# A change to a kernel

A Trainium2 kernel in raw Bass. Each change is traced through the code before it is run; then its result is given, and at the end why.

## The inputs

From the reference program:

~~~python
D_MODEL = 1024
BATCH = 1
SEQ = 128
DEPTH = 4
DEC_BATCH = 1
DEC_SEQ = 256
PAST_LEN = 128
GRID_W = 64
N_MIXERS = 3
N_GDN = (DEPTH + 2) // 3
N_GQA = (DEPTH + 1) // 3
N_MLA = DEPTH // 3
GDN_HEADS = 8
GDN_DK = 128
GDN_DV = 128
GDN_CONV = 5
GDN_CHUNK = 64
GDN_QKV = GDN_HEADS * (2 * GDN_DK + GDN_DV)
GDN_IN = GDN_QKV + GDN_HEADS * GDN_DV + 4 * GDN_HEADS
DT_MIN = 0.001
DT_MAX = 0.1
GQA_HEADS = 8
GQA_KV_HEADS = 2
GQA_GROUP = GQA_HEADS // GQA_KV_HEADS
GQA_HEAD_DIM = 128
GQA_IN = (GQA_HEADS + 2 * GQA_KV_HEADS) * GQA_HEAD_DIM
MLA_HEADS = 8
MLA_Q_LORA = 512
MLA_KV_LORA = 256
MLA_NOPE = 128
MLA_ROPE = 64
MLA_V = 128
MLA_IN = MLA_Q_LORA + MLA_KV_LORA + MLA_ROPE
N_EXPERTS = 16
N_GROUPS = 4
EXPERTS_PER_GROUP = N_EXPERTS // N_GROUPS
GROUP_SCORE_TOPK = 2
TOP_K = 2
D_EXPERT = 256
ROPE_THETA = 10000.0
Q_BLOCK = 128
ALPHA = (2 * DEPTH) ** 0.25
BETA_INIT = (8 * DEPTH) ** -0.25
NORM_EPS = 1e-6
kernel_name = "hybrid_flow_trunk_ctx_prefix_step"
~~~

The reference program's inputs, by name, type and shape:

~~~text
x_prompt: float32 [1, 128, 1024]
x_sample: float32 [1, 256, 1024]
state_gdn: float32 [1, 2, 2, 8, 128, 128]
cache_gqa_k: float32 [1, 1, 128, 2, 128]
cache_gqa_v: float32 [1, 1, 128, 2, 128]
cache_mla_ckv: float32 [1, 1, 128, 256]
cache_mla_krope: float32 [1, 1, 128, 64]
c: float32 [1, 1024]
c_ctx: float32 [1024]
w_ada: float32 [4, 1024, 6144]
b_ada: float32 [4, 6144]
ln_mix_g: float32 [4, 1024]
ln_mix_b: float32 [4, 1024]
ln_ffn_g: float32 [4, 1024]
ln_ffn_b: float32 [4, 1024]
gdn_w_in: float32 [2, 1024, 4128]
gdn_conv: float32 [2, 5, 3072]
gdn_a_log: float32 [2, 2, 8]
gdn_dt_bias: float32 [2, 2, 8]
gdn_norm_g: float32 [2, 128]
gdn_w_out: float32 [2, 1024, 1024]
gqa_w_in: float32 [1, 1024, 1536]
gqa_q_norm: float32 [1, 128]
gqa_k_norm: float32 [1, 128]
gqa_w_out: float32 [1, 1024, 1024]
mla_w_in: float32 [1, 1024, 832]
mla_q_norm: float32 [1, 512]
mla_kv_norm: float32 [1, 256]
mla_w_q_up: float32 [1, 512, 1536]
mla_w_kv_up: float32 [1, 256, 2048]
mla_w_out: float32 [1, 1024, 1024]
router_w: float32 [1024, 16]
router_b: float32 [16]
moe_w_gate: float32 [4, 16, 1024, 256]
moe_w_up: float32 [4, 16, 1024, 256]
moe_w_down: float32 [4, 16, 256, 1024]
~~~

## The kernel

This version passes the check below. Parts that the changes do not touch are left out, as marked.

~~~python
from collections import namedtuple
from contextlib import ExitStack
import numpy as np
import concourse.bass as bass
from concourse import mybir
F32 = mybir.dt.float32
F32R = mybir.dt.float32r
I32 = mybir.dt.int32
ALU = mybir.AluOpType
ACT = mybir.ActivationFunctionType
AX = mybir.AxisListType
P = 128
D = 1024
KT = D // P
CTX, LAT = 128, 256
T = CTX + LAT
TT = T // P
PAST = 128
NK = T + PAST
DEPTH = 4
KINDS = ["gdn", "gqa", "mla", "gdn"]
H = 8
# ... lines 23 to 26 left out
NE, NG, EPG = 16, 4, 4
# ... lines 28 to 31 left out
EPS = 1e-6
BIG = 1e30
RING = 8
UNIT = 2 * KT * P
ADA_UNITS = 6 * D * KT // UNIT
EXPERT = 3 * KT * DE
PARTS = EXPERT // UNIT
BLOCKS = 2 * NG
# ... lines 40 to 45 stand in the diff
OUT_UNITS = [UNIT] * 4
MIX_UNITS = {
    "gdn": [UNIT] * (2 * H) + OUT_UNITS,
    "gqa": [UNIT] * 6 + OUT_UNITS,
    "mla": [UNIT] * 3 + [KT * 64] + [4 * 2 * 192] * 4 + [UNIT] * 2 + OUT_UNITS,
}
MOE_STEPS = [("G", 0, m) for m in range(8)]
for _x in range(NE):
    _group, _turn = divmod(_x - 6, EPG)
# ... lines 55 to 78 left out
_open, _p = [], 0
# ... lines 80 to 98 left out
ADA_PLAN = [(("start", 0), 4), (("head", 0), 2 * H)]
# ... lines 100 to 103 left out
ADA_AT = {}
_q = 0
for _key, _n in ADA_PLAN:
    ADA_AT[_key] = _q
    _q += _n
assert _q == ADA_PAIRS
def gdn_order(l):
    order = [("w", 0, 0), ("w", 0, 1)]
    for h in range(H):
        for half in range(2):
            if h + 1 < H:
                order.append(("w", h + 1, half))
# ... lines 116 to 121 stand in the diff
        nonlocal u
        at[key] = u
        u += n
    stage(("start", 0), 2 * 4)
    for l, kind in enumerate(KINDS):
        ada = l < DEPTH - 1
# ... lines 128 to 137 stand in the diff
        stage(("out", l), len(OUT_UNITS))
        if ada:
            stage(("mid", l), 4)
        stage(("moe", l), PARTS * NE)
        if ada:
            stage(("tail", l), 4)
    return at, u
CONSTS = {}
CONST_COLS = 0
# ... lines 147 to 153 stand in the diff
PARAM_COLS = 0
for _name, _n in [("cond", KT * 2), ("b_ada", DEPTH * 48), ("ln_g", DEPTH * 2 * KT), ("ln_b", DEPTH * 2 * KT),
                  ("conv", 2 * H * 3 * TAPS), ("gdn_g", 2), ("gqa_q", 1), ("gqa_k", 1), ("mla_q", 4), ("mla_kv", 2),
                  ("router_w", KT * 32), ("router_b", NE), ("a_log", 2 * 16), ("dt_bias", 2 * 16),
                  ("w_ab", 2 * KT * 32)]:
    PARAMS[_name] = (PARAM_COLS, _n)
    PARAM_COLS += _n
def const_table():
    c = np.zeros((P, CONST_COLS), np.float32)
    def put(name, a):
        o, n = CONSTS[name]
        c[:a.shape[0], o:o + n] = a
# ... lines 166 to 181 left out
    for n in (P, P // 2):
# ... lines 183 to 187 left out
        full = np.zeros((n, P), np.float32)
# ... lines 189 to 200 left out
    put("iota", np.broadcast_to(np.concatenate([i, i + T], axis=1).astype(np.float32), (P, 2 * P)))
    base = np.array([T * g for g in range(NG)] + [T * g + P * b for g in range(NG) for b in (1, 2)], np.float32)[None]
    put("block_base", np.broadcast_to(base, (P, 12)))
    put("block_slot", base + np.arange(P)[:, None])
    put("first4", np.broadcast_to(np.arange(4, 0, -1.0)[None, :], (P, 4)))
# ... lines 206 to 211 stand in the diff
SLOT = [1, 0, 2]
Step = namedtuple("Step", "seg t half c0 bank first last before")
SCAN_STEPS = [(0, 0), (1, 0), (0, 1), (1, 1), (0, 2), (0, 3)]
def scan_plan():
    plan = {}
# ... lines 217 to 219 left out
        before = SCAN_STEPS.index((seg, k - 1)) if k else None
# ... lines 221 to 231 left out
INVERSE = {0: ("n", None, 0), 1: ("ndt", "nd", 1), 2: ("nd", "ndt", 2), 4: ("pb", "pa", 1), 5: ("pa", "pb", 2),
# ... lines 233 to 235 left out
INVERSE_COPY = {1: "pa", 2: "pb", 4: "nd", 5: "ndt", 7: "pa", 9: "pb", 10: "nd", 12: "pb", 13: "nd"}
class Chain:
    def __init__(self, eng, sem):
        self.eng, self.sem, self.base, self.n = eng, sem, 0, 0
    def step(self, ins):
        ins.then_inc(self.sem, 1)
        self.n += 1
    def wait(self):
        self.eng.wait_ge(self.sem, self.base + self.n)
# ... lines 245 to 251 left out
def trunk(nc, I, O):
    unit_at, n_units = unit_plan()
    with ExitStack() as ctx:
# ... lines 255 to 262 left out
        bufh = sb("bufh", [P, KT, T])
# ... lines 264 to 273 left out
        SCRATCH = 20600
        with nc.sbuf_tensor("bufo", [P, KT, T], F32) as bufo, nc.sbuf_tensor("scratch", [P, SCRATCH], F32) as scratch:
            pass
        ps = ctx.enter_context(nc.psum_tensor("ps", [P, 8, 512], F32))
        def C(name, rows=P):
            o, n = CONSTS[name]
            return con[0:rows, o:o + n]
        def R(name):
            o, n = PARAMS[name]
            return par[:, o:o + n]
# ... lines 284 to 299 left out
        ones, ident = C("ones"), C("ident")
# ... lines 301 to 336 left out
        a_p = c(2, T)
        a_pt = c(2, 3, P)
        a_st = c(2, 4)
        a_tmp = c(2, LAT)
        shared = c.at
        q_qkv = c(12, T)
# ... lines 343 to 348 stand in the diff
        m_sq = c(6, T)
        m_kr = c(T)
        m_ckv = c(2, NK)
        m_krall = c(NK)
# ... lines 353 to 376 left out
        ring_free = sem("ring_free")
        ada_zero, cond_ready, h_act, h_dve, ax_ready = sems("ada_zero cond_ready h_act h_dve ax_ready")
# ... lines 379 to 383 left out
        tile_mm, y_out = sems("tile_mm y_out")
# ... lines 385 to 401 left out
        (sc_mm, max_done, exp_done, p_done, pt_mm, pt_ev, pv_mm, oh_ev) = sems(
            "sc_mm max_done exp_done p_done pt_mm pt_ev pv_mm oh_ev")
# ... lines 404 to 410 left out
        X = moe_sems("x_")
        x_w = sem("x_w")
        tiles_at, n_tiles = {}, 0
        for l, kind in enumerate(KINDS):
# ... lines 415 to 420 left out
        def unit(u):
            return ring[:, u % RING, :]
        def landed(eng, u, turn=0):
            eng.wait_ge(ring_full[u % RING], turn * 16 + 16 * (u // RING + 1))
        def wait_h(eng, n, k):
            if k < H_ACT:
                eng.wait_ge(h_act, H_ACT * n + k + 1)
            else:
                eng.wait_ge(h_dve, (KT - H_ACT) * n + k - H_ACT + 1)
        def wait_all_h(eng, n):
            wait_h(eng, n, H_ACT - 1)
            wait_h(eng, n, KT - 1)
        def used(eng, u, shift=0):
            eng.wait_ge(ring_free, shift + (u + 1))
        def tile_done(eng, stage, l, n):
            if n % 2 == 0:
                eng.wait_ge(tile_mm, tiles_at[stage, l] + n // 2 + 1)
            else:
# ... lines 439 to 444 stand in the diff
            sp.dma_start(par[:, :], I["params"]).then_inc(params_in, 16)
            def load(src, u, cols=UNIT):
                if u >= RING:
                    used(sp, u - RING)
                sp.dma_start(unit(u)[:, 0:cols], src).then_inc(ring_full[u % RING], 16)
            def ada_stage(stage, l):
                for k in range(2 * dict(ADA_PLAN)[stage, l]):
                    load(I["w_ada"][2 * ADA_AT[stage, l] + k], unit_at[stage, l] + k)
            ada_stage("start", 0)
            for l, kind in enumerate(KINDS):
                u0, uo = unit_at["mix", l], unit_at["out", l]
                if kind == "gdn":
                    order = gdn_order(l)
                    for n, (what, h, k) in enumerate(order):
                        if what == "w":
                            load(I["gdn_w_in"][li_of[l] * 2 * H + 2 * h + k], u0 + n)
                        else:
                            load(I["w_ada"][2 * ADA_AT["head", l] + 4 * h + k], u0 + n)
# ... lines 463 to 471 stand in the diff
                    for k in range(3):
                        load(I["mla_w_in"][k], u0 + k)
                    load(I["mla_w_kr"], u0 + 3, KT * 64)
                    ada_stage("mixer", l)
# ... lines 476 to 486 left out
                u0 = unit_at["moe", l]
# ... lines 488 to 497 left out
        def _(pe):
            mm = nc.tensor.matmul
            def ada_unit(q, u, x, part=None, turn=0):
                if part != 1:
                    landed(pe, u, turn)
                    if x == 0 and not (isinstance(q, int) and q == 0):
                        pe.wait_ge(mod_ready, q)
                w = unit(u).rearrange("p (k c) -> p k c", k=KT)
                for turn_of in range(2) if part is None else (part,):
                    for group in range(4):
                        kt = 2 * group + turn_of
                        last = mm(ps[32 * group:32 * group + 2, 7, 2 * P * x:2 * P * x + 2 * P], silc[:, kt, :],
                                  w[:, kt, :], start=(turn_of == 0), stop=(turn_of == 1))
                if part != 0:
                    last.then_inc(ring_free, 1)
            def ada_turn(q):
                pe.wait_ge(ada_row_ready, q + 1)
                for m in range(4):
                    last = mm(ps[:, 7, 2 * m:2 * m + 2], ada_row[:, P * m:P * m + P], C("ada_sum"),
                              start=True, stop=True)
# ... lines 518 to 524 stand in the diff
                    if t % 2 == 0:
                        landed(pe, u0 + t // 2)
                    w = unit(u0 + t // 2).rearrange("p (m k c) -> p m k c", m=2, k=KT)
                    wait_bank(t)
                    for kt in range(KT):
                        if stage == "in" and t == 0:
                            wait_h(pe, 2 * l, kt)
                        last = mm(ps[:, banks[t % len(banks)], 0:T], w[:, t % 2, kt, :], rhs[:, kt, :],
                                  start=(kt == 0), stop=(kt == KT - 1))
                    last.then_inc(tile_mm if t % 2 == 0 else ring_free, 1)
# ... lines 535 to 833 left out
            def attention(l, heads, first_head, scores, values, pairs={}):
                a0 = att_at[l] + TT * first_head
                units = [(h, qt) for h in heads for qt in range(TT)]
                def score(n):
                    h, qt = units[n]
                    nk = P if qt == 0 else T
                    k0 = 0 if qt == 0 else P
                    if a0 + n >= 2:
                        pe.wait_ge(exp_done, a0 + n - 1)
                    scores(ps[:, n % 2, 0:nk], h, slice(P * qt, P * qt + P), slice(k0, k0 + nk)).then_inc(sc_mm, 1)
                score(0)
                for n, (h, qt) in enumerate(units):
# ... lines 846 to 851 left out
                    tiles = [0] if qt == 0 else [1, 2, 3]
                    pe.wait_ge(p_done, a0 + n + 1)
                    if a0 + n >= 2:
                        pe.wait_ge(pt_ev, a0 + n - 1)
# ... lines 856 to 858 left out
                    last.then_inc(pt_mm, 1)
                    pe.wait_ge(pt_ev, a0 + n + 1)
                    hn = a0 // TT + n // TT
                    if qt == 0 and hn >= 2:
                        pe.wait_ge(oh_ev, hn - 1)
                    for m, kt in enumerate(tiles):
# ... lines 865 to 909 stand in the diff
                u = unit_at["mix", l] + 3
                landed(pe, u)
                w = unit(u)[:, 0:KT * 64].rearrange("p (k c) -> p k c", k=KT)
                pe.wait_ge(raw_ev, 12 + 5)
                for kt in range(KT):
                    last = mm(ps[0:64, 0, 0:T], w[:, kt, :], bufh[:, kt, :], start=(kt == 0), stop=(kt == KT - 1))
                last.then_inc(ring_free, 1)
                ada_pair("mixer", l, 0)
                for m, tiles in enumerate((range(4), range(4, 6))):
                    for n in tiles:
                        pe.wait_ge(at_sq, 10 + n + 1)
                        last = mm(ps[:, 2 + m, 0:T], ones, m_sq[:, n, :], start=(n == tiles[0]), stop=(n == tiles[-1]))
                    last.then_inc(at_nmm, 1)
                ada_turn(ADA_AT["mixer", l])
                ada_pair("mixer", l, 1)
# ... lines 925 to 931 stand in the diff
                ada_turn(ADA_AT["mixer", l] + 1)
                for half in range(2):
                    mla_half(l, half)
                project_out(l, oh_ev, 2 * H)
            def mla_half(l, half):
# ... lines 937 to 945 left out
                if half:
                    pe.wait_ge(oh_ev, H + 4)
# ... lines 948 to 984 left out
                def scores(out, h, q, keys):
                    mm(out, m_qn[:, h % 4, q], m_kn[:, h % 4, keys], start=True, stop=False)
                    return mm(out, m_qr[0:64, h % 4, q], m_krall[0:64, keys], start=False, stop=True)
# ... lines 988 to 1193 left out
            for l, kind in enumerate(KINDS):
                {"gdn": gdn, "gqa": gqa, "mla": mla}[kind](l)
                layer_norm(2 * l, bufh, bufo, lambda k: pe.wait_ge(r_ready, KT * l + k + 1),
                           ("mid", l) if l + 1 < DEPTH else None)
                moe(l)
                layer_norm(2 * l + 1, bufx, bufh, lambda k: pe.wait_ge(F["sc_ev"], KT * (NG * l + NG - 1) + k + 1),
# ... lines 1200 to 1203 left out
        def _(act):
            op = nc.scalar.activation
            a = Chain(act, chain_a)
            def copy(out, in_, **kw):
                return op(out, in_, ACT.Copy, **kw)
            def ada_copy(q, u, shift=0):
# ... lines 1210 to 1216 stand in the diff
                              bias=h_gb[:, n % 2, 1, k, seg:seg + 1])
                last.then_inc(h_act, 1)
            def first_modulated():
                for k in range(H_ACT):
                    for seg, cols in enumerate((CTXS, LATS)):
                        last = op(bufh[:, k, cols], bufx[:, k, cols], ACT.Identity, scale=mrow(0, 1, k, seg),
                                  bias=mrow(0, 0, k, seg))
                    last.then_inc(h_act, 1)
            def layer_norm(n, rbuf, sqbuf, stage=None):
                op(lnr[:, 7:8], C("eps"), ACT.Sqrt)
                act.wait_ge(mean_mm, n + 1)
                copy(lnt[:, 0, :], ps[:, 5, 0:T]).then_inc(mean_taken, 1)
                for q in range(4):
                    act.wait_ge(centred, 4 * n + q + 1)
                    op(sqbuf[:, 2 * q:2 * q + 2, :], rbuf[:, 2 * q:2 * q + 2, :], ACT.Square).then_inc(squared, 1)
# ... lines 1232 to 1234 left out
                copy(lnt[:, 1, :], ps[:, 5, 0:T]).then_inc(var_taken, 1)
                act.wait_ge(var_tok, n + 1)
                sums = ps[:, 2, 0:2 * TT].rearrange("p (t c) -> p t c", t=TT)
# ... lines 1238 to 1241 left out
                for k in range(H_ACT):
# ... lines 1243 to 1245 left out
                    else:
                        op(bufx[:, k, :], bufo[:, k, :], ACT.Identity, scale=ln_g[:, n, k:k + 1],
                           bias=ln_b[:, n, k:k + 1]).then_inc(h_act, 1)
# ... lines 1249 to 1263 left out
            def head_silu(l, n, m):
                nn = li_of[l] * H + n
                act.wait_ge(conv_done, nn * 3 + m + 1)
                dst = g_qkv2[:, n % 2, SLOT[m], :]
# ... lines 1268 to 1380 left out
            def scan(l, h):
                hh = li_of[l] * H + h
                n, more = h + 1, h + 1 < H
                def values(r):
                    for d in range(2):
# ... lines 1386 to 1388 left out
                        copy(g_v2[rows, s.seg, s.half, d, :], ps[rows, s.bank, P:2 * P],
                             scale=g_all[rows, 4, s.t, 8 * d + h:8 * d + h + 1]).then_inc(v_done, 1)
# ... lines 1391 to 1413 left out
            def attention(l, heads, first_head, scale, pairs={}):
                a0 = att_at[l] + TT * first_head
                units = [(h, qt) for h in heads for qt in range(TT)]
                def exps(n):
                    nk = P if units[n][1] == 0 else T
                    act.wait_ge(max_done, a0 + n + 1)
                    if a0 + n >= 2:
                        act.wait_ge(pt_mm, a0 + n - 1)
                    op(a_p[:, n % 2, 0:nk], ps[:, n % 2, 0:nk], ACT.Exp, scale=scale, bias=a_st[:, n % 2, 1:2],
                       accum_out=a_st[:, n % 2, 2:3]).then_inc(exp_done, 1)
                exps(0)
                for n, (h, qt) in enumerate(units):
                    if n + 1 < len(units):
                        exps(n + 1)
                    nk = 1 if qt == 0 else 3
                    act.wait_ge(pt_mm, a0 + n + 1)
                    if a0 + n >= 2:
                        act.wait_ge(pv_mm, a0 + n - 1)
                    copy(a_pt[:, n % 2, 0:nk, :].rearrange("p t c -> p (t c)"),
                         ps[:, 2 + n % 2, 0:P * nk]).then_inc(pt_ev, 1)
                    if qt == TT - 1:
                        act.wait_ge(pv_mm, a0 + n + 1)
# ... lines 1436 to 1464 stand in the diff
                    copy(m_c[:, t, :], ps[:, t % 2, 0:T]).then_inc(raw_ev, 1)
                    act.wait_ge(raw_ev, 12 + t + 1)
                    op(m_sq[:, t, :], m_c[:, t, :], ACT.Square).then_inc(at_sq, 1)
                used(act, unit_at["mix", l] + 3)
# ... lines 1469 to 1475 stand in the diff
                for half in range(2):
                    job = 0
                    ups = 13 * half
                    for k in range(2):
                        for hd in range(2):
                            for rows, dst in ((P, m_qn), (64, m_qr)):
# ... lines 1482 to 1486 left out
                                copy(dst[0:rows, 2 * k + hd, :], ps[0:rows, (job + 1) % 2, 0:T]).then_inc(up_ev, 1)
                                job += 1
                    for n in range(8):
# ... lines 1490 to 1494 left out
                        dst = m_kn[:, n, :] if n < 4 else m_v[:, n - 4, :]
                        copy(dst, ps[:, (job + 1) % 2, 0:512]).then_inc(up_ev, 1)
# ... lines 1497 to 1611 left out
        def _(dve):
# ... lines 1613 to 1615 left out
            def ada_add(q):
                dve.wait_ge(ada_tr, q + 1)
                at = q * 4
                if isinstance(q, int):
                    rows, bias = mod_pairs[:, q, :], b_pairs[:, 4 * q:4 * q + 4]
                else:
                    rows, bias = mod_pairs[:, q, :], b_pairs[:, bass.ds(at, 4)]
                tt_(rows.rearrange("p (m s) -> p m s", s=2), ps[:, 7, 0:8].rearrange("p (m s) -> p m s", s=2),
                    wide(bias, 2), ALU.add).then_inc(mod_ready, 1)
# ... lines 1625 to 1888 left out
            def attention(l, heads, first_head, scale, pairs={}):
                a0 = att_at[l] + TT * first_head
                units = [(h, qt) for h in heads for qt in range(TT)]
                def maximum(n):
                    nk = P if units[n][1] == 0 else T
                    dve.wait_ge(sc_mm, a0 + n + 1)
                    v.step(V.reduce_max(a_st[:, n % 2, 0:1], ps[:, n % 2, 0:nk], AX.X))
                    v.wait()
                    ts_(a_st[:, n % 2, 1:2], a_st[:, n % 2, 0:1], -scale, None, ALU.mult).then_inc(max_done, 1)
                maximum(0)
                for n, (h, qt) in enumerate(units):
                    if n + 1 < len(units):
                        maximum(n + 1)
                    nk = P if qt == 0 else T
                    dve.wait_ge(exp_done, a0 + n + 1)
                    v.step(V.reciprocal(a_st[:, n % 2, 3:4], a_st[:, n % 2, 2:3]))
                    v.wait()
                    pb = a_p[:, n % 2, 0:nk]
                    ts_(pb, pb, a_st[:, n % 2, 3:4], None, ALU.mult).then_inc(p_done, 1)
                    if n - 1 in pairs:
                        ada_add(ADA_AT["heads", l] + pairs[n - 1])
            def rotate(dst, x, bank, rows, cos, sin, before):
                if before:
                    dve.wait_ge(rot_done, before)
                n = x.shape[1]
                rot = ps[0:rows, bank, 0:n * LAT].rearrange("p (n c) -> p n c", n=n)
                tmp = a_tmp[0:rows, 0:n, :]
                v.step(tt_(tmp, rot, spread(C(sin, rows), n), ALU.mult))
# ... lines 1917 to 1945 stand in the diff
                for n in range(6):
# ... lines 1947 to 1953 stand in the diff
                    V.tensor_copy(m_ckv[:, n, P + PAST:NK], m_c[:, 4 + n, LATS]).then_inc(own_ready, 1)
                dve.wait_ge(rot_mm, 6)
                dve.wait_ge(raw_ev, 12 + 7)
                rotate(m_krall[0:64, P + PAST:NK].rearrange("p (o c) -> p o c", o=1),
                       m_kr[0:64, LATS].rearrange("p (o c) -> p o c", o=1), 4, 64, "cos64", "sin64",
                       5).then_inc(rot_done, 1)
                ada_add(ADA_AT["mixer", l] + 1)
                for half in range(2):
                    for m in range(2):
                        dve.wait_ge(rot_mm, 6 + 2 * half + m + 1)
                        x = m_qr[0:64, 2 * m:2 * m + 2, LATS]
                        rotate(x, x, 4 + m, 64, "cos64", "sin64", 6 + 2 * half + m).then_inc(rot_done, 1)
                        dve.wait_ge(rot_done, 6 + 2 * half + m + 1)
                    attention(l, range(4 * half, 4 * half + 4), 4 * half, MLA_SCALE, {} if half else MLA_PAIRS)
                residual(l, lambda k: ps[:, k % 2, :], bufh, lambda k: tile_done(dve, "out", l, k))
            def route(l):
                ada = l < DEPTH - 1
                score, sel, t1, t2, t3, o1, o2, comb, oh, m3 = e_rt
# ... lines 1972 to 1975 left out
                pair = sel.rearrange("p (g a b) -> p g a b", a=2, b=2)
# ... lines 1977 to 1981 left out
                first, second, third = t3[:, 0:12], t3[:, 12:24], t3[:, 24:36]
# ... lines 1983 to 2199 left out
        def _(pool):
# ... lines 2201 to 2269 left out
            def head_start(l, n):
# ... lines 2271 to 2276 left out
                G.tensor_tensor(nd, g_inv["n"].rearrange("p d t c -> p (d t) c"), spread(C("c16"), 2 * TT), ALU.mult)\
                    .then_inc(nd_done, 1)
                pool.wait_ge(nd_done, nn + 1)
                G.tensor_tensor(x, nd, spread(C("cid"), 2 * TT), ALU.add).then_inc(x1_done, 1)
# ... lines 2281 to 2295 stand in the diff
                pool.wait_ge(cache_out, 16 * 4)
            pool.dma_start(con[:, :], I["consts"]).then_inc(consts_in, 16)
            pool.dma_start(bufx[:, :, :], I["x"]).then_inc(x_in, 16)
            pool.wait_ge(params_in, 16)
# ... lines 2300 to 2313 left out
def layout(x_prompt, x_sample, state_gdn, cache_gqa_k, cache_gqa_v, cache_mla_ckv, cache_mla_krope,
# ... lines 2315 to 2320 left out
    def units(w, width=2 * P):
# ... lines 2322 to 2326 left out
    hd = H * P
# ... lines 2328 to 2336 left out
        np.stack([feat(c_ctx), feat(c[0])], axis=2).reshape(P, -1), feat(b_ada),
# ... lines 2338 to 2344 left out
    ada = cc(w_ada.reshape(DEPTH, KT, P, ADA_UNITS, 2 * P).transpose(0, 3, 2, 1, 4)).reshape(DEPTH * ADA_UNITS, P, -1)
# ... lines 2346 to 2375 left out
~~~

## The check

Each version is built for the chip and then run in the instruction-level simulator with its race detector on. The run must end, and the outputs must be finite and agree with the reference within bounds. A version can fail by a data race, a semaphore race, a deadlock, NaN or inf, wrong values, a read of memory that it has not written, or a refusal by the build. The simulator fills memory that was never written with NaN and refuses most reads of bytes that still belong to an earlier tile.

## Change 1, to the kernel above

~~~diff
--- before.py
+++ after.py
@@ -40,6 +40,16 @@
 H_ACT = 5
 TOKEN_BANKS = (0, 1, 3, 4)
 MLA_PAIRS = {0: 0, 2: 1, 4: 2, 6: 3, 8: 4, 10: 5}
+GQA_TILES = (H, H + 1, H + 2, H + 3) + tuple(range(H))
+GQA_LOADS = [("w", 0), ("w", 1), ("w", 2), ("ada", 0), ("ada", 1), ("w", 3), ("ada", 2), ("w", 4), ("ada", 3), ("w", 5),
+             ("ada", 4), ("ada", 5), ("ada", 6), ("ada", 7)]
+GQA_PIECES = {}
+for _p in range(3):
+    for _turn, (_t, _k0, _k1) in enumerate([(0, 0, 3), (0, 3, 6), (0, 6, 8), (1, 0, 4), (1, 4, 8)]):
+        GQA_PIECES[6 * _p - 1 + _turn] = (6 + 2 * _p + _t, _k0, _k1)
+GQA_CLOSE = {4: 1, 10: 2, 16: 3}
+GQA_ADA_UNITS = {4: (2, 0), 10: (3, 0), 16: (4, 0), 17: (5, 0), 18: (5, 1), 19: (6, 0), 20: (6, 1), 21: (7, 0), 22: (7, 1)}
+GQA_ADA_TURNS = {5: 2, 11: 3, 17: 4, 19: 5, 21: 6, 23: 7}
 CTXS, LATS = slice(0, CTX), slice(CTX, T)
 QK_SCALE = P ** -0.5
 MLA_SCALE = (P + P // 2) ** -0.5
@@ -116,6 +126,8 @@
             if l == 0:
                 order += [("ada", h, 2 * half), ("ada", h, 2 * half + 1)]
     return order
+def gqa_offset(what, j):
+    return sum(1 if kind == "w" else 2 for kind, _ in GQA_LOADS[:GQA_LOADS.index((what, j))])
 def unit_plan():
     at, u = {}, 0
     def stage(key, n):
@@ -128,10 +140,11 @@
         if kind == "gdn":
             stage(("mix", l), len(gdn_order(l)))
         else:
-            first = 6 if kind == "gqa" else 4
-            stage(("mix", l), first)
-            stage(("mixer", l), 2 * dict(ADA_PLAN)["mixer", l])
-            if kind == "mla":
+            if kind == "gqa":
+                stage(("mix", l), 6 + 2 * dict(ADA_PLAN)["mixer", l])
+            else:
+                stage(("mix", l), 4)
+                stage(("mixer", l), 2 * dict(ADA_PLAN)["mixer", l])
                 stage(("mix2", l), 3)
                 stage(("heads", l), 12)
                 stage(("mix3", l), 3)
@@ -147,7 +160,7 @@
 for _name, _n in [("ident", P), ("ones", P), ("le0", P), ("le1", P), ("lt0", P), ("lt1", P), ("cinv0", 64), ("cinv1", 64),
                   ("clt0", 64), ("clt1", 64), ("c16", 64), ("c32", 64), ("c64", 64), ("cid", 64), ("before", P), ("rot128", P), ("rot64", P),
                   ("cos128", LAT), ("sin128", LAT), ("cos64", LAT), ("sin64", LAT), ("iota", 2 * P),
-                  ("ada_sum", 2), ("fold", P), ("fold_experts", NE), ("block_base", 12), ("block_slot", 12), ("first4", 4), ("first16", 16), ("group_off", 4), ("eps", 1), ("eps_o", 1)]:
+                  ("ada_sum", 2), ("fold", P), ("fold_experts", NE), ("block_base", 12), ("block_slot", 12), ("first4", 4), ("first16", 16), ("group_off", 4), ("eps", 1), ("eps_o", 1), ("eps_q", 1)]:
     CONSTS[_name] = (CONST_COLS, _n)
     CONST_COLS += _n
 PARAMS = {}
@@ -206,6 +219,7 @@
     put("first16", np.broadcast_to(np.arange(16, 0, -1.0)[None, :], (P, 16)))
     put("group_off", np.broadcast_to(T * np.arange(NG, dtype=np.float32)[None, :], (P, NG)))
     put("eps", np.full((P, 1), EPS))
+    put("eps_q", np.full((P, 1), EPS * P))
     put("eps_o", np.full((P, 1), EPS * EPS / QK_SCALE ** 2))
     return c
 Q_NORM = (EPS * P) ** 0.5 / QK_SCALE
@@ -343,6 +357,7 @@
         q_sq = c(10, T)
         q_kall = c(2, NK)
         q_vall = c(2, NK // P, P)
+        q_root = c(H * TT)
         c = Carve()
         c(shared)
         m_c = c(6, T)
@@ -439,6 +454,17 @@
                 used(eng, unit_at["mix" if stage == "in" else "out", l] + n // 2)
         def head_unit(l, what, j, n):
             return unit_at["mix", l] + gdn_order(l).index((what, j, n))
+        def gqa_unit(what, j, x=0):
+            return unit_at["mix", 1] + gqa_offset(what, j) + x
+        def ada_place(stage, l, n, x):
+            if (stage, l) == ("mixer", 1):
+                return gqa_unit("ada", n, x)
+            return unit_at[stage, l] + 2 * n + x
+        def gqa_tile_done(eng, pos):
+            if pos % 2 == 0:
+                eng.wait_ge(tile_mm, tiles_at["in", 1] + pos // 2 + 1)
+            else:
+                used(eng, gqa_unit("w", pos // 2))
         block = ctx.enter_context(nc.Block())
         @block.sync
         def _(sp):
@@ -463,9 +489,12 @@
                     for k in range(4):
                         load(I["gdn_w_out"][4 * li_of[l] + k], uo + k)
                 elif kind == "gqa":
-                    for k in range(6):
-                        load(I["gqa_w_in"][k], u0 + k)
-                    ada_stage("mixer", l)
+                    for what, j in GQA_LOADS:
+                        if what == "w":
+                            load(I["gqa_w_in"][GQA_TILES[2 * j] // 2], gqa_unit("w", j))
+                        else:
+                            for x in range(2):
+                                load(I["w_ada"][2 * (ADA_AT["mixer", l] + j) + x], gqa_unit("ada", j, x))
                     for k in range(4):
                         load(I["gqa_w_out"][k], uo + k)
                 else:
@@ -518,7 +547,7 @@
                 last.then_inc(ada_tr, 1)
             def ada_pair(stage, l, n):
                 for x in range(2):
-                    ada_unit(ADA_AT[stage, l] + n, unit_at[stage, l] + 2 * n + x, x)
+                    ada_unit(ADA_AT[stage, l] + n, ada_place(stage, l, n, x), x)
             def project(l, stage, first, n, rhs, banks, wait_bank, tiles=None):
                 u0 = unit_at["mix" if stage == "in" else "out", l]
                 for t in range(first, first + n):
@@ -865,45 +894,111 @@
                         last = mm(ps[:, 4 + (n // TT) % 2, P * qt:P * qt + P], values(h, kt), a_pt[:, n % 2, m, :],
                                   start=(m == 0), stop=(m == len(tiles) - 1))
                     last.then_inc(pv_mm, 1)
+            def gqa_proj(l, pos, k0=0, k1=KT):
+                u = gqa_unit("w", pos // 2)
+                w = unit(u).rearrange("p (m k c) -> p m k c", m=2, k=KT)
+                bank = pos if pos < 4 else 6
+                if k0 == 0:
+                    if pos % 2 == 0:
+                        landed(pe, u)
+                    if pos > 4:
+                        pe.wait_ge(at_sq, pos - 2)
+                        if pos % 2 == 0:
+                            pe.wait_ge(at_dev, 2 + (pos - 4) // 2)
+                for kt in range(k0, k1):
+                    if pos == 0:
+                        wait_h(pe, 2 * l, kt)
+                    last = mm(ps[:, bank, 0:T], w[:, pos % 2, kt, :], bufh[:, kt, :], start=(kt == 0), stop=(kt == KT - 1))
+                if k1 == KT:
+                    last.then_inc(tile_mm if pos % 2 == 0 else ring_free, 1)
+            def gqa_pair_ready(p):
+                pe.wait_ge(at_sq, 2 + 2 * p + 2)
+                for hd in range(2):
+                    for t in range(TT):
+                        o = 384 + 2 * (TT * hd + t)
+                        last = mm(ps[:, 6, o:o + 2], q_sq[:, 2 * p + hd, P * t:P * t + P], ones[:, 0:2],
+                                  start=True, stop=True)
+                last.then_inc(at_nmm, 1)
+                gqa_rotate(2 * p, p + 1)
+            def gqa_rotate(first, n):
+                if n:
+                    pe.wait_ge(rot_done, n)
+                for m in range(2):
+                    last = mm(ps[:, 5, LAT * m:LAT * m + LAT], C("rot128"), q_qkv[:, first + m, LATS],
+                              start=True, stop=True)
+                last.then_inc(rot_mm, 1)
             def gqa(l):
-                project(l, "in", 0, 12, bufh, (0, 1), lambda t: pe.wait_ge(raw_ev, t - 1) if t >= 2 else None)
-                for n in range(10):
-                    pe.wait_ge(at_sq, n + 1)
-                    if n >= 2:
-                        pe.wait_ge(at_dev, n - 1)
-                    if n == 3:
-                        ada_pair("mixer", l, 0)
-                    elif n == 6:
-                        ada_turn(ADA_AT["mixer", l])
-                        ada_pair("mixer", l, 1)
-                    mm(ps[:, 2 + n % 2, 0:T], ones, q_sq[:, n, :], start=True, stop=True).then_inc(at_nmm, 1)
-                ada_turn(ADA_AT["mixer", l] + 1)
-                ada_pair("mixer", l, 2)
-                pe.wait_ge(raw_ev, 12)
+                for pos in range(3):
+                    gqa_proj(l, pos)
+                for kv in range(2):
+                    pe.wait_ge(at_sq, kv + 1)
+                    mm(ps[:, 4 + kv, 0:T], ones, q_sq[:, H + kv, :], start=True, stop=True).then_inc(at_nmm, 1)
+                gqa_proj(l, 3)
+                gqa_proj(l, 4)
+                pe.wait_ge(raw_ev, 4)
                 for kv in range(2):
                     for t in range(TT):
                         last = nc.tensor.transpose(ps[:, kv, P * t:P * t + P], q_qkv[:, 10 + kv, P * t:P * t + P], ident)
                     last.then_inc(vt_mm, 1)
-                ada_turn(ADA_AT["mixer", l] + 2)
-                ada_pair("mixer", l, 3)
-                for n in range(5):
-                    pe.wait_ge(at_normed, 2 * n + 2)
+                gqa_proj(l, 5)
+                pe.wait_ge(at_normed, 2)
+                gqa_rotate(H, 0)
+                ada_pair("mixer", l, 0)
+                gqa_pair_ready(0)
+                ada_turn(ADA_AT["mixer", l])
+                ada_pair("mixer", l, 1)
+                gqa_proj(l, *GQA_PIECES[-1])
+                units = [(h, qt) for h in range(H) for qt in range(TT)]
+                pe.wait_ge(own_ready, 2)
+                pe.wait_ge(cache_in, 16 * 2)
+                def score(n):
+                    h, qt = units[n]
+                    if n % 6 == 0:
+                        pe.wait_ge(rot_done, 2 + n // 6)
                     if n >= 2:
-                        pe.wait_ge(rot_done, n - 1)
-                    for m in range(2):
-                        last = mm(ps[:, 4 + n % 2, LAT * m:LAT * m + LAT], C("rot128"), q_qkv[:, 2 * n + m, LATS],
-                                  start=True, stop=True)
-                    last.then_inc(rot_mm, 1)
-                    ada_turn(ADA_AT["mixer", l] + n + 3)
-                    if n < 4:
-                        ada_pair("mixer", l, n + 4)
-                pe.wait_ge(rot_done, 5)
-                pe.wait_ge(own_ready, 2)
+                        pe.wait_ge(exp_done, n - 1)
+                    keys = slice(0, P) if qt == 0 else slice(P, NK)
+                    mm(ps[:, n % 2, 0:keys.stop - keys.start], q_qkv[:, h, P * qt:P * qt + P], q_kall[:, h // 4, keys],
+                       start=True, stop=True).then_inc(sc_mm, 1)
+                def turn(n):
+                    qt = units[n][1]
+                    pe.wait_ge(p_done, n + 1)
+                    if n >= 2:
+                        pe.wait_ge(pt_ev, n - 1)
+                    for m in range(1 if qt == 0 else 3):
+                        last = nc.tensor.transpose(ps[:, 2 + n % 2, P * m:P * m + P], a_p[:, n % 2, P * m:P * m + P],
+                                                   ident)
+                    last.then_inc(pt_mm, 1)
+                def value(n):
+                    h, qt = units[n]
+                    pe.wait_ge(pt_ev, n + 1)
+                    if qt == 0 and h:
+                        pe.wait_ge(oh_ev, h)
+                    tiles = [0] if qt == 0 else [1, 2, 3]
+                    for m, kt in enumerate(tiles):
+                        last = mm(ps[:, 4, P * qt:P * qt + P], q_vall[:, h // 4, kt, :], a_pt[:, n % 2, m, :],
+                                  start=(m == 0), stop=(m == len(tiles) - 1))
+                    last.then_inc(pv_mm, 1)
                 pe.wait_ge(vt_ev, 2)
-                pe.wait_ge(cache_in, 16 * 2)
-                def scores(out, h, q, keys):
-                    return mm(out, q_qkv[:, h, q], q_kall[:, h // 4, keys], start=True, stop=True)
-                attention(l, range(H), 0, scores, lambda h, kt: q_vall[:, h // 4, kt, :])
+                score(0)
+                ada_turn(ADA_AT["mixer", l] + 1)
+                for n in range(H * TT):
+                    if n + 1 < H * TT:
+                        score(n + 1)
+                    turn(n)
+                    if n:
+                        value(n - 1)
+                    if n in GQA_ADA_TURNS:
+                        ada_turn(ADA_AT["mixer", l] + GQA_ADA_TURNS[n])
+                    if n in GQA_PIECES:
+                        gqa_proj(l, *GQA_PIECES[n])
+                    if n in GQA_CLOSE:
+                        gqa_pair_ready(GQA_CLOSE[n])
+                        ada_pair("mixer", l, GQA_ADA_UNITS[n][0])
+                    elif n in GQA_ADA_UNITS:
+                        pair, x = GQA_ADA_UNITS[n]
+                        ada_unit(ADA_AT["mixer", l] + pair, gqa_unit("ada", pair, x), x)
+                value(H * TT - 1)
                 project_out(l, oh_ev, H)
             def mla(l):
                 project(l, "in", 0, 6, bufh, (0, 1), lambda t: pe.wait_ge(raw_ev, 12 + t - 1) if t >= 2 else None)
@@ -925,7 +1020,7 @@
                 pe.wait_ge(raw_ev, 12 + 7)
                 mm(ps[0:64, 4, 0:LAT], C("rot64", 64)[:, 0:64], m_kr[0:64, LATS],
                    start=True, stop=True).then_inc(rot_mm, 1)
-                pe.wait_ge(at_normed, 10 + 6)
+                pe.wait_ge(at_normed, 6 + 6)
                 pe.wait_ge(cache_in, 16 * 4)
                 pe.wait_ge(own_ready, 2 + 4)
                 pe.wait_ge(rot_done, 6)
@@ -1210,7 +1305,7 @@
                 used(act, u, shift)
                 copy(ada_row[:, :], ps[:, 7, :]).then_inc(ada_row_ready, 1)
             def ada_stage(stage, l, n):
-                ada_copy(ADA_AT[stage, l] + n, unit_at[stage, l] + 2 * n + 1)
+                ada_copy(ADA_AT[stage, l] + n, ada_place(stage, l, n, 1))
             def modulated(n, k, src):
                 for seg, cols in enumerate((CTXS, LATS)):
                     last = op(bufh[:, k, cols], src[:, k, cols], ACT.Identity, scale=h_gb[:, n % 2, 0, k, seg:seg + 1],
@@ -1436,29 +1531,68 @@
                         copy(bufo[:, h, :], ps[:, 4 + (n // TT) % 2, 0:T]).then_inc(oh_ev, 1)
                     if n in pairs:
                         ada_stage("heads", l, pairs[n])
+            def gqa_taken(pos):
+                bank = pos if pos < 4 else 6
+                t = GQA_TILES[pos]
+                gqa_tile_done(act, pos)
+                if t < H:
+                    copy(q_qkv[:, t, :], ps[:, bank, 0:T], scale=R("gqa_q")).then_inc(raw_ev, 1)
+                else:
+                    copy(q_qkv[:, t, :], ps[:, bank, 0:T]).then_inc(raw_ev, 1)
+                if t < 10:
+                    op(q_sq[:, t, :], ps[:, bank, 0:T], ACT.Square).then_inc(at_sq, 1)
+            def gqa_roots(p):
+                act.wait_ge(at_nmm, 2 + p + 1)
+                sums = ps[:, 6, 384:384 + 4 * TT].rearrange("p (n o) -> p n o", o=2)[:, :, 0]
+                op(q_root[:, 2 * TT * p:2 * TT * p + 2 * TT], sums, ACT.Sqrt, bias=C("eps_q")).then_inc(at_dev, 1)
             def gqa(l):
-                for t in range(12):
-                    tile_done(act, "in", l, t)
-                    copy(q_qkv[:, t, :], ps[:, t % 2, 0:T]).then_inc(raw_ev, 1)
-                    if t < 10:
-                        act.wait_ge(raw_ev, t + 1)
-                        op(q_sq[:, t, :], q_qkv[:, t, :], ACT.Square).then_inc(at_sq, 1)
-                for n in range(10):
-                    act.wait_ge(at_nmm, n + 1)
-                    op(q_sq[:, n, :], ps[:, 2 + n % 2, 0:T], ACT.Sqrt, bias=C("eps"), scale=1.0 / P).then_inc(at_dev, 1)
-                    if n == 4 or n == 7:
-                        ada_stage("mixer", l, n // 7)
-                ada_stage("mixer", l, 2)
-                act.wait_ge(ax_ready, 2 * l + 1)
-                act.wait_ge(own_ready, 2)
+                for pos in range(3):
+                    gqa_taken(pos)
+                for kv in range(2):
+                    act.wait_ge(at_nmm, kv + 1)
+                    op(q_sq[:, H + kv, :], ps[:, 4 + kv, 0:T], ACT.Sqrt, bias=C("eps"), scale=1.0 / P).then_inc(at_dev, 1)
+                gqa_taken(3)
+                gqa_taken(4)
                 for kv in range(2):
                     act.wait_ge(vt_mm, kv + 1)
                     src = ps[:, kv, 0:T].rearrange("p (t c) -> p t c", t=TT)
                     copy(q_vall[:, kv, 0, :], src[:, 0, :])
                     copy(q_vall[:, kv, 2:4, :], src[:, 1:3, :]).then_inc(vt_ev, 1)
-                for n in range(3, 8):
-                    ada_stage("mixer", l, n)
-                attention(l, range(H), 0, QK_SCALE)
+                gqa_taken(5)
+                ada_stage("mixer", l, 0)
+                gqa_roots(0)
+                ada_stage("mixer", l, 1)
+                act.wait_ge(ax_ready, 2 * l + 1)
+                def exps(n):
+                    nk = P if n % TT == 0 else T
+                    act.wait_ge(max_done, n + 1)
+                    op(a_p[:, n % 2, 0:nk], ps[:, n % 2, 0:nk], ACT.Exp, scale=q_root[:, n:n + 1],
+                       bias=a_st[:, n % 2, 1:2], accum_out=a_st[:, n % 2, 2:3]).then_inc(exp_done, 1)
+                def head_out(h):
+                    act.wait_ge(pv_mm, TT * h + TT)
+                    copy(bufo[:, h, :], ps[:, 4, 0:T]).then_inc(oh_ev, 1)
+                exps(0)
+                for n in range(H * TT):
+                    if n + 1 < H * TT:
+                        if n:
+                            act.wait_ge(pt_mm, n)
+                        exps(n + 1)
+                    nk = 1 if n % TT == 0 else 3
+                    act.wait_ge(pt_mm, n + 1)
+                    if n >= 2:
+                        act.wait_ge(pv_mm, n - 1)
+                    copy(a_pt[:, n % 2, 0:nk, :].rearrange("p t c -> p (t c)"),
+                         ps[:, 2 + n % 2, 0:P * nk]).then_inc(pt_ev, 1)
+                    if n and n % TT == 0:
+                        head_out(n // TT - 1)
+                    if n in GQA_PIECES and GQA_PIECES[n][2] == KT:
+                        gqa_taken(GQA_PIECES[n][0])
+                    if n in GQA_CLOSE:
+                        gqa_roots(GQA_CLOSE[n])
+                        ada_stage("mixer", l, GQA_ADA_UNITS[n][0])
+                    elif n in GQA_ADA_UNITS and GQA_ADA_UNITS[n][1]:
+                        ada_stage("mixer", l, GQA_ADA_UNITS[n][0])
+                head_out(H - 1)
             def mla(l):
                 for t in range(6):
                     tile_done(act, "in", l, t)
@@ -1469,7 +1603,7 @@
                 copy(m_kr[0:64, :], ps[0:64, 0, 0:T]).then_inc(raw_ev, 1)
                 ada_stage("mixer", l, 0)
                 for m, n in enumerate((512, 256)):
-                    act.wait_ge(at_nmm, 10 + m + 1)
+                    act.wait_ge(at_nmm, 6 + m + 1)
                     op(m_sq[:, m, :], ps[:, 2 + m, 0:T], ACT.Sqrt, bias=C("eps"), scale=1.0 / n).then_inc(at_dev, 1)
                 ada_stage("mixer", l, 1)
                 act.wait_ge(ax_ready, 2 * l + 1)
@@ -1917,29 +2051,53 @@
                 v.step(tt_(x, x, spread(C(cos, rows), n), ALU.mult))
                 v.wait()
                 return tt_(dst, x, tmp, ALU.add)
+            def gqa_pair_ready(p):
+                dve.wait_ge(rot_mm, p + 2)
+                x = q_qkv[:, 2 * p:2 * p + 2, LATS]
+                rotate(x, x, 5, P, "cos128", "sin128", p + 1).then_inc(rot_done, 1)
+                dve.wait_ge(at_dev, 2 + p + 1)
+                roots = q_root[:, 2 * TT * p:2 * TT * p + 2 * TT]
+                V.reciprocal(roots, roots).then_inc(at_normed, 1)
             def gqa(l):
-                for n in range(10):
-                    dve.wait_ge(at_dev, n + 1)
-                    v.step(V.reciprocal(q_sq[:, n, :], q_sq[:, n, :]))
+                for kv in range(2):
+                    dve.wait_ge(at_dev, kv + 1)
+                    v.step(V.reciprocal(q_sq[:, H + kv, :], q_sq[:, H + kv, :]))
                     v.wait()
-                    g = R("gqa_q") if n < H else R("gqa_k")
-                    stt(q_qkv[:, n, :], q_qkv[:, n, :], g, q_sq[:, n, :], ALU.mult, ALU.mult).then_inc(at_normed, 1)
-                    if n == 3 or n == 6:
-                        ada_add(ADA_AT["mixer", l] + n // 6)
-                ada_add(ADA_AT["mixer", l] + 2)
-                dve.wait_ge(at_normed, 10)
+                    stt(q_qkv[:, H + kv, :], q_qkv[:, H + kv, :], R("gqa_k"), q_sq[:, H + kv, :],
+                        ALU.mult, ALU.mult).then_inc(at_normed, 1)
+                dve.wait_ge(at_normed, 2)
                 for kv in range(2):
                     V.tensor_copy(q_kall[:, kv, 0:CTX], q_qkv[:, H + kv, CTXS]).then_inc(own_ready, 1)
-                for n in range(5):
-                    dve.wait_ge(rot_mm, n + 1)
-                    x = q_qkv[:, 2 * n:2 * n + 2, LATS]
-                    dst = x if n < 4 else q_kall[:, :, P + PAST:NK]
-                    rotate(dst, x, 4 + n % 2, P, "cos128", "sin128", n).then_inc(rot_done, 1)
-                    ada_add(ADA_AT["mixer", l] + n + 3)
-                attention(l, range(H), 0, QK_SCALE)
+                dve.wait_ge(rot_mm, 1)
+                rotate(q_kall[:, :, P + PAST:NK], q_qkv[:, H:H + 2, LATS], 5, P, "cos128", "sin128", 0).then_inc(rot_done, 1)
+                gqa_pair_ready(0)
+                ada_add(ADA_AT["mixer", l])
+                def weights(n):
+                    nk = P if n % TT == 0 else T
+                    if n % 6 == 0:
+                        dve.wait_ge(at_normed, 2 + n // 6 + 1)
+                    dve.wait_ge(sc_mm, n + 1)
+                    v.step(V.reduce_max(a_st[:, n % 2, 0:1], ps[:, n % 2, 0:nk], AX.X))
+                    v.wait()
+                    ts_(a_st[:, n % 2, 1:2], a_st[:, n % 2, 0:1], q_root[:, n:n + 1], -1.0, ALU.mult, ALU.mult)\
+                        .then_inc(max_done, 1)
+                    dve.wait_ge(exp_done, n + 1)
+                    v.step(V.reciprocal(a_st[:, n % 2, 3:4], a_st[:, n % 2, 2:3]))
+                    v.wait()
+                    pb = a_p[:, n % 2, 0:nk]
+                    ts_(pb, pb, a_st[:, n % 2, 3:4], None, ALU.mult).then_inc(p_done, 1)
+                weights(0)
+                ada_add(ADA_AT["mixer", l] + 1)
+                for n in range(H * TT):
+                    if n + 1 < H * TT:
+                        weights(n + 1)
+                    if n in GQA_ADA_TURNS:
+                        ada_add(ADA_AT["mixer", l] + GQA_ADA_TURNS[n])
+                    if n in GQA_CLOSE:
+                        gqa_pair_ready(GQA_CLOSE[n])
                 residual(l, lambda k: ps[:, k % 2, :], bufh, lambda k: tile_done(dve, "out", l, k))
             def mla(l):
-                dve.wait_ge(at_dev, 10 + 2)
+                dve.wait_ge(at_dev, 6 + 2)
                 v.step(V.reciprocal(m_sq[:, 0:2, :], m_sq[:, 0:2, :]))
                 ada_add(ADA_AT["mixer", l])
                 v.wait()
@@ -1947,7 +2105,7 @@
                     g = R("mla_q")[:, n:n + 1] if n < 4 else R("mla_kv")[:, n - 4:n - 3]
                     stt(m_c[:, n, :], m_c[:, n, :], g, m_sq[:, 0 if n < 4 else 1, :],
                         ALU.mult, ALU.mult).then_inc(at_normed, 1)
-                dve.wait_ge(at_normed, 10 + 6)
+                dve.wait_ge(at_normed, 6 + 6)
                 v.step(V.tensor_copy(m_krall[0:64, 0:CTX], m_kr[0:64, CTXS]))
                 for n in range(2):
                     V.tensor_copy(m_ckv[:, n, 0:CTX], m_c[:, 4 + n, CTXS]).then_inc(own_ready, 1)
@@ -2281,15 +2439,15 @@
             def gqa(l):
                 pool.dma_start(q_kall[:, :, P:P + PAST], I["cache_k"]).then_inc(cache_in, 16)
                 pool.dma_start(q_vall[:, :, 1, :], I["cache_v"]).then_inc(cache_in, 16)
-                pool.wait_ge(at_normed, 10)
-                pool.wait_ge(raw_ev, 12)
+                pool.wait_ge(at_normed, 2)
+                pool.wait_ge(raw_ev, 4)
                 pool.dma_start(O["cache_k"], q_qkv[:, 8:10, CTXS]).then_inc(cache_out, 16)
                 pool.dma_start(O["cache_v"], q_qkv[:, 10:12, CTXS]).then_inc(cache_out, 16)
                 pool.wait_ge(cache_out, 16 * 2)
             def mla(l):
                 pool.dma_start(m_ckv[:, :, P:P + PAST], I["cache_ckv"]).then_inc(cache_in, 16)
                 pool.dma_start(m_krall[0:64, P:P + PAST], I["cache_kr"]).then_inc(cache_in, 16)
-                pool.wait_ge(at_normed, 10 + 6)
+                pool.wait_ge(at_normed, 6 + 6)
                 pool.wait_ge(raw_ev, 12 + 7)
                 pool.dma_start(O["cache_ckv"], m_c[:, 4:6, CTXS]).then_inc(cache_out, 16)
                 pool.dma_start(O["cache_kr"], m_kr[0:64, CTXS]).then_inc(cache_out, 16)
~~~

### Trace

1. Hunks in order:
   - Tables GQA_TILES, GQA_LOADS, GQA_PIECES, GQA_CLOSE, GQA_ADA_UNITS and GQA_ADA_TURNS, and helper `gqa_offset`.
   - `unit_plan`: the gqa layer becomes one stage of 6+16 units.
   - Constant `eps_q` and buffer `q_root` of 24 columns.
   - Helpers `gqa_unit`, `ada_place`, `gqa_tile_done`.
   - SP: new load order.
   - PE: `gqa_proj` (banks 0-3, 6), pair sums in bank 6 columns 384-395, rotations in bank 5, values in bank 4, scores in 0/1, transposes in 2/3.
   - ACT: squares from PSUM, roots, pipelined exps.
   - DVE: `weights`, pair rotations, reciprocals.
   - MLA bases for at_nmm, at_dev and at_normed go from 10 to 6.
   - Pool waits become at_normed 2 and raw_ev 4.

2. Does ring order equal consumption order, as `used` (ring_free >= u+1) demands? Offsets: w0 0, w1 1, w2 2, ada0 3-4, ada1 5-6, w3 7, ada2 8-9, w4 10, ada3 11-12, w5 13, ada4 14-15, ada5 16-17, ada6 18-19, ada7 20-21. PE frees w0, w1, w2 at pos 1, 3, 5, then pairs 0 and 1, w3 at n=3, pair 2 at n=4, w4 at n=9, pair 3 at n=10, w5 at n=15, pair 4 at n=16, and single units at n=17 to 22. The orders match, and 22 units equals the old 6+16.

3. Are the weights the right tiles? `GQA_TILES[2 * j] // 2` gives 4, 5, 0, 1, 2, 3, and `pos % 2` selects the even or odd tile. Tiles 8, 9 are K and 10, 11 are V. Correct.

4. Could accumulation in bank 6 be broken? The Trainium skill's PSUM page says a first matmul clears the written bits of the whole bank. Pieces for pos 6 run at n=-1, 0, 1 and for pos 7 at 2, 3; the sums are issued at n=4, after pos 7 has closed. Pos 8/9 run at 5-9 with sums at 10; pos 10/11 run at 11-15 with sums at 16. No start lands inside an open group. Each sum is a single start/stop matmul, so later clearing leaves its data alone.

5. Bank 6 reuse across engines. at_sq counts t8=1, t9=2, t0=3, and so on. Pos 5 waits for 3 (pos 4 squared), pos 6 for 4 plus at_dev 3 (roots 0), pos 7 for 5, pos 8 for 6 plus at_dev 4, and pos 11 for 9. The Square follows the Copy on ACT, a strict FIFO, so it also covers the copy's read. Sums wait at_sq 2+2p+2 = 4, 6, 8, 10. Every reader is finished before PE writes.

6. Other banks. Transposes into 0/1 wait raw_ev 4, after pos 0-3 are taken; score(0) follows vt_ev 2. The kv sums in 4/5 are read before at_normed 2, which the bank 5 rotation waits on. `gqa_rotate(2p, p+1)` waits for the preceding rot_done. Value(3) at n=4 waits oh_ev 1, given by ACT after pv_mm 3. Scores wait exp_done n-1. No overlap remains. Earlier tenants of 2, 3, 4 and 6 are in omitted lines; pos 0 waits for all eight h tiles.

7. Arithmetic. Previously q·g/sqrt(mean+eps) was multiplied by P^-0.5. Now root = sqrt(sum + eps·P), and its reciprocal is P^-0.5/sqrt(mean+eps). The square is taken from raw PSUM, without g. The sum matmul has tokens on output partitions, so column 6p+3·hd+t equals unit n. The bias is -max times the root's reciprocal, with root positive. The copy scales by a [P,1] pointer over features, as g did, before rotation. Values agree.

8. Who writes `q_root` before reads? ACT writes it, DVE waits at_dev 3+p, inverts and increments at_normed. `weights` waits at_normed 3, 4, 5, 6 at n=0, 6, 12, 18. ACT reads it after max_done n+1, itself issued after that wait. `eps_q` is put in the constant table. The printed gqa carve from `a_p` is about 12.5 thousand columns against 20600.

9. Attention buffers. exps(n+1) waits pt_mm n, so turn(n-1) has read that a_p slot and p_done n precedes it, which also frees the a_st sum. The a_pt copy waits pv_mm n-1. The a_st bias slot is rewritten after DVE saw exp_done for n-2. In each case the two-slot reuse is ordered.

10. Deadlock, start: PE pos 0-2, kv sums, pos 3, 4, V transposes, pos 5. ACT takes 0-2, both roots, 3, 4, V, 5. Each wait refers to something earlier. PE pair_ready(0) needs at_sq 4 from taken(5), ahead of ACT's ada_stage(0). PE pair 1 needs mod_ready from DVE's ada_add(0), which needs roots(0), whose sums PE already issued.

11. Deadlock, middle and end. At n=4 PE issues score(5), turn, value(3), sums, rotation and pair 2. ACT gives roots(1) and the row; DVE closes pair 1, giving rot_done 3 and at_normed 4 for score(6) and weights(6). At n=17 PE has issued score(18) (rot_done 5 from DVE n=16) before turn 4 and unit (5,0), whose mod_ready comes from DVE ada_add(4) after weights(18); of PE's counts exps(18) itself waits only for pt_mm 17, besides max_done 19 from DVE. Turns at 19, 21, 23 follow rows made at ACT n=18, 20, 22. No cycle.

12. Counts left for MLA: at_sq 10, at_nmm 2+4=6, at_dev 6, at_normed 6, rot_mm 1+4=5, rot_done 5, raw_ev 12, own_ready 2, 24 each for the score/exp/pt/pv group, oh_ev 8. The changed bases match. MLA head 8 in bank 4 waits only oh_ev 7, while gqa head 7 now used bank 4; `project_out(l, oh_ev, H)` consumes head 7's bufo copy, so PE has passed oh_ev 8.

13. Removed own_ready wait on ACT: it guarded q_vall writes, yet q_vall is a separate carve from q_kall, and pos 0's h waits put earlier layers behind. `bufh` is now read up to n=15; `residual` writes it only after out tiles from the same PE queue. Pool's cache output reads CTXS columns, which rotations never touch.

14. Weighing: nothing traced leads to a failure. The riskiest new access is bank 6 shared by projections and pair sums, closed by `pe.wait_ge(at_dev, 2 + (pos - 4) // 2)` with the at_sq waits. Residual doubt lies in omitted lines: earlier bank tenants and any other use of the changed counts. The forecast is a pass.

Verdict before the run: it passes the check (chance of passing: 85 in 100).

### Result

The version passed the check. It also gave the right result on a Trainium2 chip.

## Why change 1 passed

A near version deadlocked:

~~~text
DeadlockException: Deadlock detected!
simulate(): machine quiescent with 61 timeline(s) still parked — deadlock:
  core 0 I-19571: parked on SemWait { wait: SyncWait { sync_type: semaphore, id: 189, ant_name: Some("at_nmm"), wait_mode: sem_ge_imm, wait_value: Some(1), wait_reg: None }, receive_overhead_ns: 8 }
  core 0 I-26900: parked on SemWait { wait: SyncWait { sync_type: semaphore, id: 190, ant_name: Some("at_dev"), wait_mode: sem_ge_imm, wait_value: Some(1), wait_reg: None }, receive_overhead_ns: 7 }
[cut]
~~~

From that version to this one:

~~~diff
--- before.py
+++ after.py
@@ -898,5 +898,5 @@
                 u = gqa_unit("w", pos // 2)
                 w = unit(u).rearrange("p (m k c) -> p m k c", m=2, k=KT)
-                bank = min(pos, 6) if pos < 4 else 6
+                bank = pos if pos < 4 else 6
                 if k0 == 0:
                     if pos % 2 == 0:
@@ -922,5 +922,6 @@
                 gqa_rotate(2 * p, p + 1)
             def gqa_rotate(first, n):
-                pe.wait_ge(rot_done, n)
+                if n:
+                    pe.wait_ge(rot_done, n)
                 for m in range(2):
                     last = mm(ps[:, 5, LAT * m:LAT * m + LAT], C("rot128"), q_qkv[:, first + m, LATS],
@@ -1535,10 +1536,10 @@
                 t = GQA_TILES[pos]
                 gqa_tile_done(act, pos)
-                if t < 10:
-                    op(q_sq[:, t, :], ps[:, bank, 0:T], ACT.Square)
                 if t < H:
                     copy(q_qkv[:, t, :], ps[:, bank, 0:T], scale=R("gqa_q")).then_inc(raw_ev, 1)
                 else:
                     copy(q_qkv[:, t, :], ps[:, bank, 0:T]).then_inc(raw_ev, 1)
+                if t < 10:
+                    op(q_sq[:, t, :], ps[:, bank, 0:T], ACT.Square).then_inc(at_sq, 1)
             def gqa_roots(p):
                 act.wait_ge(at_nmm, 2 + p + 1)
~~~

The easiest place to break is the count chain at the start of `gqa`. PE issues each kv sum only after `pe.wait_ge(at_sq, kv + 1)`; that sum gives `at_nmm`, ACT's Sqrt gives `at_dev`, and DVE waits for that.

In this version `gqa_taken` ends the Square with `.then_inc(at_sq, 1)`. Positions 0 and 1 give counts 1 and 2 for tiles 8 and 9, positions 2 and 3 give none, and positions 4 to 11 give 3 to 10.

In the near version the Square had no increment. PE would stop at `at_sq` 1, so no kv sum is issued. The message shows a wait for `at_nmm` >= 1, likely ACT's in the kv Sqrt loop, and one for `at_dev` >= 1, likely DVE's first. PE's own wait is not in the printed part.

The rule comes from the code and the message: a wait for a value above 0 passes only if some reachable instruction raises its semaphore. The same counts also guard bank 6: `pe.wait_ge(at_sq, pos - 2)` holds the next projection until the last was squared, and `at_dev` holds even positions from 6 on until ACT's Sqrt in `gqa_roots` has read the pair sums.

The same hunk also moves the Square behind the Copy. The move alone raises no semaphore, but it lets the Square's increment cover the Copy's read of the bank, as step 5 says. The other two differing places are inert: `min(pos, 6)` equals `pos` below 4, and a wait for `rot_done` >= 0 always passes.

The trace in hindsight. The forecast was right. Step 5 decided it: it counted `at_sq` from `gqa_taken` as 1, 2, 3 and matched those counts to PE's waits, the very chain that the near version lacked. Steps 10 and 11 ordered the rest. Step 6 left earlier tenants of banks 2, 3, 4 and 6 to omitted lines, and step 13 said what the removed `own_ready` wait on ACT guarded without a printed line that says so. Step 14 kept both omitted tenants and other uses of the changed counts as doubts; the passed check found no fault from either, and the chip run gave right values.

To carry over. When a change moves a producer into a new helper, as `gqa_taken` here, check that each semaphore still waited on elsewhere is raised there, and count its increments against every wait, those of the following layer included.
